# A change to a kernel

A Trainium2 kernel in Tile for eight cores. Each change is traced through the code before it is run; then its result is given, and at the end why.

## The inputs

From the reference program:

~~~python
D_MODEL = 1024
BATCH = 1
SEQ = 256
DEPTH = 2
D_FF = 2816
NORM_EPS = 1e-6
HY_WIDTH = D_MODEL // 4
HY_ORDER = 2
HY_SHORT = 3
HY_BANDS = 16
HY_EMB = 1 + 2 * HY_BANDS
HY_FILTER_HIDDEN = 64
HY_FAST_DECAY_PCT = 0.3
HY_SLOW_DECAY_PCT = 1.5
HY_DECAY_TARGET = 1e-2
HY_DECAY_SHIFT = 0.0
HY_IN = (HY_ORDER + 1) * HY_WIDTH
MLA_HEADS = 4
MLA_QK_NOPE = 128
MLA_QK_ROPE = 64
MLA_V_HEAD = 128
MLA_Q_LORA = D_MODEL // 4
MLA_KV_LORA = D_MODEL // 8
MLA_WIDTH = MLA_HEADS * MLA_V_HEAD
ROPE_BASE = 10000.0
Q_BLOCK = 128
GLA_HEADS = 4
GLA_WIDTH = D_MODEL // 4
GLA_KEY = GLA_WIDTH // 2
GLA_DK = GLA_KEY // GLA_HEADS
GLA_DV = GLA_WIDTH // GLA_HEADS
GLA_GATE_RANK = 16
GLA_GATE_NORM = 16.0
GLA_CHUNK = 64
MIX_WIDTH = HY_WIDTH + MLA_WIDTH + GLA_WIDTH
IN_SPLITS = (HY_IN, MLA_Q_LORA, MLA_KV_LORA, MLA_QK_ROPE, GLA_KEY, GLA_KEY, GLA_WIDTH, GLA_GATE_RANK, GLA_GATE_RANK, GLA_WIDTH)
IN_WIDTH = sum(IN_SPLITS)
kernel_name = 'hybrid_hyena_mla_gla_macaron_encoder'
~~~

The reference program's inputs, by name, type and shape, before any split over the cores:

~~~text
x: bfloat16 [1, 256, 1024]
ffn1_norm: bfloat16 [2, 1024]
ffn1_w_gate: bfloat16 [2, 1024, 2816]
ffn1_w_up: bfloat16 [2, 1024, 2816]
ffn1_w_down: bfloat16 [2, 2816, 1024]
mix_norm: bfloat16 [2, 1024]
w_in: bfloat16 [2, 1024, 2016]
hy_conv_w: bfloat16 [2, 3, 768]
hy_conv_b: bfloat16 [2, 768]
hy_filt_w1: bfloat16 [2, 33, 64]
hy_filt_b1: bfloat16 [2, 64]
hy_filt_freq1: bfloat16 [2, 64]
hy_filt_w2: bfloat16 [2, 64, 64]
hy_filt_b2: bfloat16 [2, 64]
hy_filt_freq2: bfloat16 [2, 64]
hy_filt_w3: bfloat16 [2, 64, 1024]
hy_skip: bfloat16 [2, 2, 256]
hy_out_norm: bfloat16 [2, 256]
mla_q_norm: bfloat16 [2, 256]
mla_w_uq: bfloat16 [2, 256, 768]
mla_kv_norm: bfloat16 [2, 128]
mla_w_ukv: bfloat16 [2, 128, 1024]
mla_out_norm: bfloat16 [2, 512]
gla_w_gate_fwd: bfloat16 [2, 16, 128]
gla_b_gate_fwd: bfloat16 [2, 128]
gla_w_gate_bwd: bfloat16 [2, 16, 128]
gla_b_gate_bwd: bfloat16 [2, 128]
gla_head_norm: bfloat16 [2, 64]
w_out: bfloat16 [2, 1024, 1024]
ffn2_norm: bfloat16 [2, 1024]
ffn2_w_gate: bfloat16 [2, 1024, 2816]
ffn2_w_up: bfloat16 [2, 1024, 2816]
ffn2_w_down: bfloat16 [2, 2816, 1024]
final_norm: bfloat16 [1024]
~~~

## The kernel

This version passes the check below. Parts that the changes do not touch are left out, as marked.

~~~python
import math
import numpy as np
import ml_dtypes
import concourse.bass as bass
from concourse import mybir
BF = mybir.dt.bfloat16
F32 = mybir.dt.float32
H16 = mybir.dt.float16
A = mybir.AluOpType
AF = mybir.ActivationFunctionType
AX = mybir.AxisListType
RG = [list(range(8))]
EPS = 1e-6
ALL8 = ("core_a", "core_b", "hbm")
LNEXP = "natural_log_exp_and_others"
SILU = "silu_and_others"
S = 256
TWO = {"XG", "ST", "xs", "xg", "g1", "s1", "u1", "sq", "st", "Rb", "h0", "h1", "h2"}
CH = ((0, 128), (128, 128), (256, 96))
def input_shard_spec():
    return {
        "ffn1_w_gate": (None, None, ALL8),
        "ffn1_w_up": (None, None, ALL8),
        "ffn1_w_down": (None, None, ALL8),
        "ffn2_w_gate": (None, None, ALL8),
        "ffn2_w_up": (None, None, ALL8),
        "ffn2_w_down": (None, None, ALL8),
        "w_out": (None, None, ALL8),
        "mla_w_uq": (None, None, ("core_a", "core_b")),
        "mla_w_ukv": (None, None, ("core_a", "core_b")),
    }
def _consts():
# ... lines 33 to 38 left out
    F = np.concatenate([fa, fb], 1)
    tile_rows = lambda m: m.reshape(-1, 128, m.shape[1]).transpose(1, 0, 2).reshape(128, -1)
    s = np.arange(256)
    TF = (s[:, None] <= s[None, :]) / 16.0
    TB = (s[:, None] >= s[None, :]) / 16.0
# ... lines 44 to 59 left out
    BIG = 30000.0
# ... lines 61 to 69 left out
    for T in range(2):
# ... lines 71 to 81 left out
        X = slice(128 * (1 - T), 128 * (1 - T) + 128)
# ... lines 83 to 107 left out
    a2 = (2.0 * math.pi * pos / 256)[:, None] * bands[None, :]
# ... lines 109 to 113 left out
    wp = win.reshape(2, 128, 8, 32).transpose(2, 1, 0, 3).reshape(8, 128, 64)
# ... lines 115 to 126 left out
class Ref:
    def __init__(self, base, chain=()):
        self.base, self.chain = base, chain
    def __getitem__(self, k):
        return Ref(self.base, self.chain + (("i", (k,), {}),))
    def _call(self, name, a, k):
        return Ref(self.base, self.chain + ((name, a, k),))
    def rearrange(self, *a, **k):
        return self._call("rearrange", a, k)
    def unsqueeze(self, *a, **k):
        return self._call("unsqueeze", a, k)
    def to_broadcast(self, *a, **k):
        return self._call("to_broadcast", a, k)
    def region(self):
        if self.chain and self.chain[0][0] == "i":
            k = self.chain[0][1][0]
            return k if isinstance(k, tuple) else (k,)
        return ()
    def resolve(self):
        x = self.base.get()
        for name, a, k in self.chain:
            x = x[a[0]] if name == "i" else getattr(x, name)(*a, **k)
        return x
class Cell:
    def __init__(self, real=None, dt=None):
        self.real, self.dt, self.ops, self.writes = real, dt, [], []
        self.psum = dt is not None
    def get(self):
        return self.real
def _span(i):
    if isinstance(i, int):
        return i, i + 1
    if isinstance(i, slice) and i.step is None:
        if all(v is None or isinstance(v, int) for v in (i.start, i.stop)):
            return i.start or 0, 1 << 30 if i.stop is None else i.stop
    return 0, 1 << 30
def _overlap(a, b):
    for i, j in zip(a, b):
        (a0, a1), (b0, b1) = _span(i), _span(j)
        if a1 <= b0 or b1 <= a0:
            return False
    return True
class Node:
    def __init__(self, idx, eng):
        self.idx, self.eng, self.calls, self.deps, self.cells, self.hooks, self.done = idx, eng, [], set(), [], [], False
        self.names = []
class Recorder:
    def __init__(self, engines, new_bank):
        self.engines, self.new_bank = engines, new_bank
        self.nodes, self.brk, self.count = [], True, 0
    def engine(self, name):
        return RecEngine(self, name)
    def add(self, eng, method, args, kw):
        outs = [v for k, v in kw.items() if k == "accum_out"]
        ins = [v for k, v in kw.items() if k not in ("accum_out", "out") and isinstance(v, Ref)]
# ... lines 182 to 218 left out
    def __init__(self, rec, name):
        self.rec, self.name = rec, name
    def __getattr__(self, method):
        return lambda *a, **k: self.rec.add(self.name, method, a, k)
ORDER = (
# ... lines 224 to 240 left out
PAD = (
# ... lines 242 to 244 left out
LOG = []
def kernel(tc, ins, outs):
    nc = tc.nc
    V, AC, PE, PL = nc.vector, nc.scalar, nc.tensor, nc.gpsimd
    pid = nc.partition_id()
    T = pid & 1
# ... lines 251 to 255 left out
    FH = {}
    def ld(**kw):
        if FH.get("hold") is not None:
            FH["hold"].append(kw)
            return None
        issued.append(nc.sync.dma_start(**kw))
        return issued[-1]
# ... lines 263 to 269 left out
    ):
        banks = [None] * 7
        turn = [0]
        def bank_tile(b, dt):
            return pp.tile([128, 512 if dt == F32 else 1024], dt, name=f"ps{b}", tag=f"ps{b}", bufs=1)
        def ps(dt=F32):
            turn[0] = (turn[0] + 1) % 7
            return bank_tile(turn[0], dt)
        def at(shape, dt, name, **kw):
            kw.setdefault("bufs", 2 if name in TWO else 1)
            return ap.tile(shape, dt, name=name, tag=name, **kw)
        xt = wp.tile([128, 2, 1024], BF, name="xt")
        for t in range(2):
            (ld, ld2)[t](out=xt[:, t, :], in_=ins["x"][0, t * 128 : t * 128 + 128, :])
        xo = wp.tile([128, 2, 128], BF, name="xo")
        cb = wp.tile([128, 896], BF, name="cb")
        ld2(out=cb[:, 0:128], in_=cb_d[:, 0:128])
        ident = cb[:, 0:128]
        Fm = wp.tile([128, 2, 512], H16, name="Fm")
        Gb = wp.tile([128, 2, 256], H16, name="Gb")
        cs = wp.tile([24, 896], BF, name="cs")
        GS = cs[0:4, 0:128]
        SEL = cs[:, 128:640].rearrange("p (c m) -> p c m", c=4)
        def cum(d, H, c0, n):
            return cb[:, bass.ds(c0 + (256 + 384 * d - 128 * H), n)]
        g0 = wp.tile([128, 8], BF, name="g0")
        ld2(out=g0[:], in_=ins["ffn1_norm"][0].rearrange("(k p) -> p k", p=128))
        ld(out=xo[:], in_=ins["x"][0, :, bass.ds(pid * 128, 128)].rearrange("(t p) d -> p t d", p=128))
        def load_gu(nm, l):
            wg = wp.tile([128, 8, 352], BF, name=f"{nm}g{l}", tag="wg", bufs=2)
            wu = wp.tile([128, 8, 352], BF, name=f"{nm}u{l}", tag="wu", bufs=2)
            for half in range(2):
                k = slice(4 * half, 4 * half + 4)
                r = slice(512 * half, 512 * half + 512)
                ld(out=wg[:, k, :], in_=ins[nm + "_w_gate"][l, r, :].rearrange("(k p) c -> p k c", p=128))
                ld(out=wu[:, k, :], in_=ins[nm + "_w_up"][l, r, :].rearrange("(k p) c -> p k c", p=128))
            return wg, wu
        def load_d(nm, l, parts=(0, 1, 2), wd=None):
            if wd is None:
                wd = wp.tile([128, 3, 8, 128], BF, name=f"{nm}d{l}", tag="wd", bufs=2)
            src = ins[nm + "_w_down"][l].rearrange("(R f) c -> f R c", R=8)
            for c in parts:
                c0, n = CH[c]
                ld(out=wd[0:n, c, :, :], in_=src[c0 : c0 + n])
            return wd
# ... lines 315 to 319 left out
        def cols2(nm, name, sl=None, n=128, p0=0):
            v = wp.tile([128, 2], BF, name=name)
            src = ins[nm][:, sl] if sl is not None else ins[nm][:, :]
            ld(out=v[p0 : p0 + n, :], in_=src.rearrange("l p -> p l"))
            for l in range(2):
                mixw[l][name] = v[:, l : l + 1]
        def load_filt():
            w1 = wp.tile([33, 2, 64], BF, name="fw1")
            nc.gpsimd.dma_start(out=w1[:], in_=ins["hy_filt_w1"][:, :, :].rearrange("l a b -> a l b"))
            w2 = wp.tile([128, 64], BF, name="fw2")
            nc.gpsimd.dma_start(out=w2[:], in_=ins["hy_filt_w2"][:, :, :].rearrange("l a b -> (l a) b"))
            bfv = wp.tile([128, 4], BF, name="fb")
            for j, nm in enumerate(("hy_filt_b1", "hy_filt_freq1", "hy_filt_b2", "hy_filt_freq2")):
                nc.gpsimd.dma_start(out=bfv[:, j : j + 1], in_=ins[nm][:, :].rearrange("l a -> (l a)").unsqueeze(1))
            return w1, w2, bfv
        def load_small_a():
            cols2("mix_norm", "mix_g", own)
            cols2("mla_kv_norm", "kv_g")
            qg = wp.tile([128, 2, 2], BF, name="qg")
            ld(out=qg[:], in_=ins["mla_q_norm"][:, :].rearrange("l (k p) -> p l k", p=128))
            wuq = wp.tile([128, 2, 2, 192], BF, name="wuq")
            ld(out=wuq[:].rearrange("p l k c -> p (l k) c"), in_=ins["mla_w_uq"][:, :, :].rearrange("l (k p) c -> p (l k) c", p=128))
            wukv = wp.tile([128, 2, 256], BF, name="wukv")
            ld(out=wukv[:], in_=ins["mla_w_ukv"][:, :, :].rearrange("l p c -> p l c"))
            wz = wp.tile([33, 2, 64], BF, name="wz")
# ... lines 345 to 352 left out
        def load_conv():
            cw = wp.tile([96, 2, 3], BF, name="cw")
            cbi = wp.tile([96, 2], BF, name="cbi")
            for j in range(3):
                sl = bass.ds(pid * 32 + j * 256, 32)
                for l in range(2):
                    nc.gpsimd.dma_start(out=cw[32 * j : 32 * j + 32, l, :], in_=ins["hy_conv_w"][l, :, sl].rearrange("a b -> b a"))
                nc.gpsimd.dma_start(out=cbi[32 * j : 32 * j + 32, :], in_=ins["hy_conv_b"][:, sl].rearrange("l b -> b l"))
            for l in range(2):
                mixw[l].update(cw=cw[:, l, :], cb=cbi[:, l : l + 1])
        def load_small_b():
            hg = wp.tile([64, 2], BF, name="hg")
            for j in range(2):
                ld(out=hg[32 * j : 32 * j + 32, :], in_=ins["hy_out_norm"][:, own32].rearrange("l p -> p l"))
            cols2("mla_out_norm", "mo_g", bass.ds(hd * 128, 128))
            cols2("gla_head_norm", "gh_g", None, 64, 64)
            cols2("ffn2_norm", "f2_g", own)
            nx = wp.tile([128, 2], BF, name="nx")
            ld(out=nx[:, 0:1], in_=ins["ffn1_norm"][1, own].unsqueeze(1))
            ld(out=nx[:, 1:2], in_=ins["final_norm"][own].unsqueeze(1))
            for l in range(2):
                mixw[l].update(hy_g=hg[:, l : l + 1], nx_g=nx[:, l : l + 1])
        def mix_cols(l):
            wi = ins["w_in"][l]
            cols = lambda c0, n: wi[:, c0 : c0 + n].rearrange("(k p) c -> p k c", p=128)
            dcols = lambda e, n: wi[:, bass.ds(e, n)].rearrange("(k p) c -> p k c", p=128)
            return cols, dcols
        def load_mix_a(l):
            cols, dcols = mix_cols(l)
            wH = wp.tile([128, 8, 96], BF, name=f"wH{l}")
            for j in range(3):
                ld(out=wH[:, :, 32 * j : 32 * j + 32], in_=dcols(pid * 32 + 256 * j, 32))
            wA = wp.tile([128, 8, 128], BF, name=f"wA{l}")
            V.memset(wA[:, :, 32:64], 0.0)
            ld(out=wA[:, :, 0:32], in_=cols(1728, 32))
            ld(out=wA[:, :, 64:128], in_=dcols(hd * 64 + 1760, 64))
            mixw[l].update(wA=wA, wH=wH)
        def load_mix_b(l, parts=(0, 1, 2, 3)):
            wi = ins["w_in"][l]
            wM = mixw[l]["wM"] if "wM" in mixw[l] else wp.tile([128, 8, 512], BF, name=f"wM{l}")
            for j in parts:
                ld(out=wM[:, 2 * j : 2 * j + 2, 0:448], in_=wi[256 * j : 256 * j + 256, 768:1216].rearrange("(k p) c -> p k c", p=128))
            mixw[l]["wM"] = wM
        def load_mix_c(l):
            cols, dcols = mix_cols(l)
            wQ = wp.tile([128, 8, 128], BF, name=f"wQ{l}")
            wK = wp.tile([128, 8, 128], BF, name=f"wK{l}")
            ld(out=wQ[:, :, 0:32], in_=dcols(hd * 32 + 1216, 32))
            ld(out=wK[:, :, 0:32], in_=dcols(hd * 32 + 1344, 32))
            wV = wp.tile([128, 8, 64], BF, name=f"wV{l}")
            ld(out=wV[:], in_=dcols(hd * 64 + 1472, 64))
            mixw[l].update(wQ=wQ, wK=wK, wV=wV)
        def load_wo(l):
            w = mixw[l]
            wo = ins["w_out"][l]
            woM = wp.tile([128, 4, 128], BF, name=f"woM{l}")
            ld(out=woM[:], in_=wo[256:768, :].rearrange("(h p) c -> p h c", p=128))
            woX = wp.tile([128, 8, 128], BF, name=f"woX{l}")
            for j in range(2):
                ld(out=woX[32 * j : 32 * j + 32, :, :], in_=wo[0:256, :].rearrange("(R p) c -> p R c", p=32))
            ld(out=woX[64:128, 0:4, :], in_=wo[768:1024, :].rearrange("(h p) c -> p h c", p=64))
            w.update(woM=woM, woX=woX)
        fw1, fw2, fbv = load_filt()
        zt = wp.tile([33, 256], F32, name="zt")
# ... lines 417 to 419 left out
        fw3 = wp.tile([128, 4, 32], BF, name="fw3")
        for l in range(2):
            ld(out=fw3[64 * l : 64 * l + 64], in_=ins["hy_filt_w3"][l].rearrange("h (j c) -> h j c", j=4)[:, :, own32])
        sk = wp.tile([1, 2, 2, 32], BF, name="sk")
        ld(out=sk[:], in_=ins["hy_skip"][:, :, own32].unsqueeze(0))
        wnd = wp.tile([128, 2, 32], F32, name="wnd")
# ... lines 426 to 432 left out
        ctt = wp.tile([128, 528], BF, name="ctt")
        cnt = wp.tile([4, 768], BF, name="cnt")
        MK = ctt[:, 0:512]
        RC = ctt[:, 512:528].rearrange("p (h d g) -> p h d g", h=2, d=2)
        NQ = cnt[:, 0:256].rearrange("p (d t) -> p d t", d=2)
        NK = cnt[:, 256:768].rearrange("p (d t) -> p d t", d=2)
        cft = wp.tile([128, 516], H16, name="cft")
        COSQ, SINQ, CSK, GST = cft[:, 0:128], cft[:, 128:256], cft[:, 256:512], cft[:, 512:516]
        def load_late():
# ... lines 442 to 445 left out
            ld(out=cnt[:], in_=cn_d[bass.ds(T, 1)].rearrange("a p c -> p (a c)"))
            FH["hold"] = small = []
            load_small_b()
            FH["hold"] = big = []
            load_mix_c(0)
            load_wo(0)
            FH["hold"] = None
            while big or small:
                for q in (big, small):
                    if q:
                        ld(**q.pop(0))
        def later(gate, f, *a):
            n0 = len(issued)
            r = f(*a)
            dep = mybir.DependencyInfo(mybir.DependencyClass.Sync, mybir.DependencyReason.DATA)
            tc.add_manual_dep(issued[n0].ins, gate.ins.name, dep, reason="load window")
            return r
        g0f = wp.tile([128, 8], F32, name="g0f")
        V.tensor_copy(g0f[:], g0[:])
        zb = wp.tile([128, 512], BF, name="zb")
        V.memset(zb[:], 0.0)
        pwarm = pw.tile([128, 512], F32, name="pwarm")
        def warm(n, cols=512):
            mm = None
            for _ in range(n):
                mm = PE.matmul(pwarm[:, 0:cols], lhsT=zb[:, 0:128], rhs=zb[:, 0:cols], start=True, stop=True)
            return mm
        identh = wp.tile([128, 128], H16, name="identh")
        V.tensor_copy(identh[:], ident)
        ones = wp.tile([128, 4], BF, name="ones")
        V.memset(ones[:, 0:1], 1.0)
        V.memset(ones[:, 1:2], 1.0 / 1024)
        V.memset(ones[:, 2:3], 1.0 / 256)
        onesb = wp.tile([128, 3, 128], BF, name="onesb")
# ... lines 480 to 482 left out
        epst = wp.tile([128, 3], F32, name="epst")
# ... lines 484 to 486 left out
        st3 = wp.tile([128, 2, 3], BF, name="st3")
# ... lines 488 to 490 left out
        V.memset(st3[:, 1, 2:3], 1.0)
        def rsqrt(out, src, tmp, scale=1.0, bias=None):
            FH["ln"] = AC.activation(tmp, src, AF.Ln, scale=scale, bias=epst[0 : tmp.shape[0], 0:1] if bias is None else bias)
            AC.activation(out, tmp, AF.Exp, scale=-0.5)
        AC.preload_act_table_set(LNEXP)
        ss4 = at([128, 2, 2], F32, "ss4")
        for half in range(2):
            for j in range(2):
                src, acc = xt[:, half, j * 512 : j * 512 + 512], ss4[:, half, j : j + 1]
                junk = ps()
                if j:
                    AC.activation(junk[:], src, AF.Square, accum_out=acc)
                else:
                    V.scalar_tensor_tensor(junk[:], src, 1.0, src, op0=A.mult, op1=A.mult, accum_out=acc)
        ss0 = at([128, 2], F32, "ss0")
        V.reduce_sum(ss0[:], ss4[:], axis=AX.X)
        ln0 = at([128, 2], F32, "ln0")
        rs0 = at([128, 2], F32, "rs0")
        rsqrt(rs0[:], ss0[:], ln0[:], scale=1.0 / 1024)
        AC.preload_act_table_set(SILU)
        XG = at([128, 8, S], H16, "XG")
        xtn = ap.tile([128, 2, 1024], H16, name="xtn", tag="YG", bufs=1)
        for half in range(2):
            for kk in (0, 512):
                V.tensor_scalar(xtn[:, half, kk : kk + 512], xt[:, half, kk : kk + 512], rs0[:, half : half + 1], None, op0=A.mult)
        for half in range(2):
            hs = slice(half * 128, half * 128 + 128)
            for kk in range(0, 8, 4):
                p = ps(H16)
                for k in range(kk, kk + 4):
                    PE.transpose(p[:, (k - kk) * 128 : (k - kk) * 128 + 128], xtn[:, half, k * 128 : k * 128 + 128], identh[:])
                if kk == 0:
                    V.tensor_tensor(
                        XG[:, kk : kk + 4, hs],
                        p[:, 0:512].rearrange("p (k t) -> p k t", k=4),
                        g0[:, kk : kk + 4].unsqueeze(2).to_broadcast([128, 4, 128]),
                        op=A.mult,
                    )
                else:
                    for k in range(kk, kk + 4):
                        AC.activation(XG[:, k, hs], p[:, (k - kk) * 128 : (k - kk) * 128 + 128], AF.Copy, scale=g0f[:, k : k + 1])
        xs = at([128, S], F32, "xs")
        p = ps(BF)
        for half in range(2):
            PE.transpose(p[:, half * 128 : half * 128 + 128], xo[:, half, :], ident)
        V.tensor_copy(xs[:], p[:, 0:256])
        def make_rb(pM, scale):
            tmp = at([128, S], F32, "lnM")
            Rb = at([128, S], F32, "Rb")
            rsqrt(Rb[:], pM[:, 0:S], tmp[:], scale=scale)
            return Rb
        def hilo_stat_mm(ST):
            pM = ps()
            PE.matmul(pM[:, 0:S], lhsT=onesb[0:8, 0, :], rhs=ST[:], start=True, stop=True)
            return pM
        def x_exchange(xg, xs, fill=None, nwarm=5, pre=0):
            XG = at([128, 8, S], BF, "XG")
            ST = at([8, S], BF, "ST")
            sq = at([128, S], BF, "sq")
            AC.activation(sq[:], xs[:], AF.Square)
            warm(pre)
            pst = ps()
            PE.matmul(pst[0:1, 0:S], lhsT=ones[:, 0:1], rhs=sq[:], start=True, stop=True)
            st = at([1, S], BF, "st")
            FH["st"] = V.tensor_copy(st[:], pst[0:1, 0:S])
            with tc.collective(replica_groups=RG, shared_outs=[XG[:], ST[:]], sems=2) as cc:
                s0, s1 = cc.sems
                cc.remote_dma_broadcast_einops(XG[:], xg[:], remote_sem=s0, repeat="R p f -> S p R f")
                cc.remote_dma_broadcast_einops(ST[:], st[:], remote_sem=s1, repeat="R p f -> S (R p) f")
                cc.wait_inc(s0, 16, acquire=[XG[:]])
                cc.wait_inc(s1, 16, acquire=[ST[:]])
            if fill is not None:
                fill()
            warm(nwarm)
            return XG, ST
        def ffn(XG, pM, mscale, wgu, wd, xs, gain, fills={}, win=None):
            wg, wu = wgu
            if pM is not None:
                Rb = make_rb(pM, mscale)
                AC.preload_act_table_set(SILU)
            if "p" in fills:
                fills["p"]()
            HG = at([128, 3, 8, S], BF, "HG", bufs=1)
            hs = []
            for c, (c0, n) in enumerate(CH):
                pg, pu = ps(), ps()
                for k in range(8):
                    PE.matmul(pg[0:n, 0:S], lhsT=wg[:, k, c0 : c0 + n], rhs=XG[:, k, :], start=(k == 0), stop=(k == 7))
                for k in range(8):
                    PE.matmul(pu[0:n, 0:S], lhsT=wu[:, k, c0 : c0 + n], rhs=XG[:, k, :], start=(k == 0), stop=(k == 7))
                s1 = at([128, S], F32, "s1")
                h = at([128, S], BF, f"h{c}")
                if pM is None:
                    AC.activation(s1[0:n, :], pg[0:n, 0:S], AF.Silu)
                    V.tensor_tensor(h[0:n, :], pu[0:n, 0:S], s1[0:n, :], op=A.mult)
                else:
                    g1 = at([128, S], F32, "g1")
                    V.tensor_tensor(g1[0:n, :], pg[0:n, 0:S], Rb[0:n, :], op=A.mult)
                    AC.activation(s1[0:n, :], g1[0:n, :], AF.Silu)
                    u1 = at([128, S], F32, "u1")
                    V.tensor_tensor(u1[0:n, :], s1[0:n, :], Rb[0:n, :], op=A.mult)
                    V.tensor_tensor(h[0:n, :], pu[0:n, 0:S], u1[0:n, :], op=A.mult)
                hs.append(h)
                if c in fills:
                    fills[c]()
            AC.preload_act_table_set(LNEXP)
            pd = ps()
            with tc.collective(replica_groups=RG, shared_outs=[HG[:, 0], HG[:, 1], HG[0:96, 2]], sems=3) as cc:
                for c, (c0, n) in enumerate(CH):
                    cc.remote_dma_broadcast_einops(HG[0:n, c], hs[c][0:n, :], remote_sem=cc.sems[c], repeat="R p f -> S p R f")
                for c, (c0, n) in enumerate(CH):
                    cc.wait_inc(cc.sems[c], 16, acquire=[HG[0:n, c]])
            xgp = at([128, S], F32, "xgp")
            V.tensor_scalar(xgp[:], xs[:], gain[:, 0:1], None, op0=A.mult)
            hg = at([128, 1], F32, "hgain")
            V.tensor_scalar(hg[:], gain[:, 0:1], 0.5, None, op0=A.mult)
            for c, (c0, n) in enumerate(CH):
                if c == 2 and "d1" in fills:
                    fills["d1"]()
                if c:
                    warm(2 if c == 1 else 1)
                for r in range(8):
                    mm = PE.matmul(
                        pd[:, 0:S], lhsT=wd[0:n, c, r, :], rhs=HG[0:n, c, r, :], start=(c == 0 and r == 0), stop=(c == 2 and r == 7)
                    )
                    if c == 1 and r == 0 and win is not None:
                        later(mm, win)
            xg = at([128, S], BF, "xg")
            V.scalar_tensor_tensor(xg[:], pd[:, 0:S], hg[:, 0:1], xgp[:], op0=A.mult, op1=A.add)
            xn = at([128, S], F32, "xs")
            V.scalar_tensor_tensor(xn[:], pd[:, 0:S], 0.5, xs[:], op0=A.mult, op1=A.add)
            return xn, xg
        TWO_PI = 2.0 * math.pi
        MAGIC = 12582912.0
        def sin_layer(pz, b, fr, name):
            a = at([128, S], F32, "fa")
            V.tensor_scalar(a[:], pz, b, fr, op0=A.add, op1=A.mult)
            n1 = at([128, S], F32, "fn")
            V.tensor_scalar(n1[:], a[:], 1.0 / TWO_PI, MAGIC, op0=A.mult, op1=A.add)
            n2 = at([128, S], F32, "fn2")
            V.tensor_scalar(n2[:], n1[:], MAGIC, None, op0=A.subtract)
            r = at([128, S], F32, "fn")
            V.scalar_tensor_tensor(r[:], n2[:], -TWO_PI, a[:], op0=A.mult, op1=A.add)
            r2 = at([128, S], F32, "fa")
            V.tensor_scalar(r2[:], r[:], 3.1415925, -3.1415925, op0=A.min, op1=A.max)
            return r2
        def sin_act(r2, name):
            o = at([128, S], F32, name)
            AC.activation(o[:], r2[:], AF.Sin)
            return o
        def filters_prep():
            w1 = at([33, 128], F32, "f1")
            V.tensor_copy(w1[:], fw1[:].rearrange("p a b -> p (a b)"))
            w2 = at([128, 128], F32, "f2")
            V.memset(w2[:], 0.0)
            for l in range(2):
                V.tensor_copy(w2[64 * l : 64 * l + 64, 64 * l : 64 * l + 64], fw2[64 * l : 64 * l + 64, :])
            w3 = at([128, 128], F32, "f3")
            V.tensor_copy(w3[:], fw3[:].rearrange("p a b -> p (a b)"))
            FH.update(w1=w1, w2=w2, w3=w3)
        def filters_hidden1():
            p1 = ps()
            PE.matmul(p1[:, 0:S], lhsT=FH["w1"][:], rhs=zt[:], start=True, stop=True)
            FH["a1"] = sin_layer(p1[:, 0:S], fbv[:, 0:1], fbv[:, 1:2], "fh1")
        def filters_hidden2():
            FH["h1"] = sin_act(FH["a1"], "fh1")
            p2 = ps()
            PE.matmul(p2[:, 0:S], lhsT=FH["w2"][:], rhs=FH["h1"][:], start=True, stop=True)
            FH["h2"] = sin_act(sin_layer(p2[:, 0:S], fbv[:, 2:3], fbv[:, 3:4], "fh2"), "fh2")
        def filters_taps():
            h2, w3 = FH["h2"], FH["w3"]
            h = at([128, 2, 2, 4, 32], F32, "hflt")
            for l in range(2):
                p3 = ps()
                rows = slice(64 * l, 64 * l + 64)
                for H in range(2):
                    PE.matmul(p3[:, H * 128 : H * 128 + 128], lhsT=h2[rows, H * 128 : H * 128 + 128], rhs=w3[rows, :], start=True, stop=True)
                for H in range(2):
                    V.tensor_tensor(
                        h[:, H, l],
                        p3[:, H * 128 : H * 128 + 128].rearrange("p (a c) -> p a c", a=4),
                        wnd[:, H, :].unsqueeze(1).to_broadcast([128, 4, 32]),
                        op=A.mult,
                    )
            hv = h[:].rearrange("p h l (o d) c -> p h (l o) d c", d=2)
            V.memset(hv[0:1, 0, :, 1, :], 0.0)
            V.tensor_tensor(hv[0:1, 0, :, 0, :], hv[0:1, 0, :, 0, :], sk[:].rearrange("p l o c -> p (l o) c"), op=A.add)
            hsum = at([128, 2, 4, 32], H16, "hsum")
            hdif = at([128, 2, 4, 32], H16, "hdif")
            for H in range(2):
                V.tensor_tensor(hsum[:, H], hv[:, H, :, 0, :], hv[:, H, :, 1, :], op=A.add)
                V.tensor_tensor(hdif[:, H], hv[:, H, :, 0, :], hv[:, H, :, 1, :], op=A.subtract)
            FH.update(hsum=hsum, hdif=hdif)
        def filters_spectra():
            hsum, hdif = FH["hsum"], FH["hdif"]
            V.tensor_copy(Gb[:], Fm[:, :, 256:512])
            V.memset(Gb[:, :, 0:1], 0.0)
            V.tensor_copy(Gb[0:1, 0, :], cs[0:1, 640:896])
            pk = ps()
            for i in range(4):
                src = hsum if i < 2 else hdif
                for H in range(2):
                    PE.matmul(
                        pk[:, i * 128 : i * 128 + 128],
                        lhsT=Fm[:, H, i * 128 : i * 128 + 128],
                        rhs=src[:, H].rearrange("p a b -> p (a b)"),
                        start=(H == 0),
                        stop=(H == 1),
                    )
            pn = ps()
            for H in range(2):
                PE.matmul(
                    pn[0:1, 0:128],
                    lhsT=Fm[:, H, 256:257],
                    rhs=hsum[:, H].rearrange("p a b -> p (a b)"),
                    start=(H == 0),
                    stop=(H == 1),
                )
            K4 = wp.tile([128, 4, 2, 2, 2, 32], F32, name="K4")
            pkv = pk[:].rearrange("p (i a c) -> p a i c", i=4, a=4)
            sc = 2.0 / 512
            AC.activation(K4[:, :, 1, 1], pkv[:, :, 0:2], AF.Copy, scale=sc)
            AC.activation(K4[:, :, 1, 0], pkv[:, :, 2:4], AF.Copy, scale=sc)
            AC.activation(K4[:, :, 0, 0], pkv[:, :, 0:2], AF.Copy, scale=sc)
            AC.activation(K4[:, :, 0, 1], pkv[:, :, 2:4], AF.Copy, scale=-sc)
            V.memset(K4[0:1, :, 1, 0, 0, :], 0.0)
            V.memset(K4[0:1, :, 0, 1, 0, :], 0.0)
            AC.activation(K4[0:1, :, 0, 0, 0, :], pkv[0:1, :, 0, :], AF.Copy, scale=0.5 * sc)
            V.tensor_scalar(
                K4[0:1, :, 1, 1, 0, :], pn[0:1, 0:128].rearrange("p (a c) -> p a c", a=4), 0.5 * sc, None, op0=A.mult
            )
            FH["K4"] = K4
        def prep_mix(l):
            w = mixw[l]
            cwf = wp.tile([96, 2], F32, name=f"cwf{l}")
            V.tensor_copy(cwf[:, 0:1], w["cw"][:, 1:2])
            V.tensor_copy(cwf[:, 1:2], w["cb"][:, 0:1])
            w["cwf"] = cwf
            qa = wp.tile([128, 2, 2, 128], BF, name=f"qa{l}")
            raw = w["wuq_raw"]
            for j in range(2):
                V.tensor_copy(qa[:, :, 0, 64 * j : 64 * j + 64], raw[:, :, 128:192])
                V.tensor_copy(qa[:, :, 1, 64 * j : 64 * j + 32], raw[:, :, 160:192])
                V.tensor_copy(qa[:, :, 1, 64 * j + 32 : 64 * j + 64], raw[:, :, 128:160])
            w["qa"] = qa
        outer_at, outer_ps = at, ps
        def mixers(l, XG, ST, xs, gain):
# ... lines 738 to 743 left out
            def new_bank(dt):
                age = lambda b: (-1, (b - turn0) % 7) if owner[b] is None else (max(n.seq for n in owner[b].ops), 0)
                free = [b for b in range(7) if owner[b] is None or all(n.done for n in owner[b].ops)]
                turn[0] = min(free, key=age)
                return bank_tile(turn[0], dt)
            rec = Recorder({"DVE": nc.vector, "ACT": nc.scalar, "PE": nc.tensor, "POOL": nc.gpsimd}, None)
            def new_cell_bank(cell):
                cell.real = new_bank(cell.dt)
                owner[turn[0]] = cell
            rec.new_bank, rec.warm = new_cell_bank, warm
            V, AC, PE, PL = rec.engine("DVE"), rec.engine("ACT"), rec.engine("PE"), rec.engine("POOL")
            live_at, live_ps = outer_at, outer_ps
            def at_(shape, dt, name, **kw):
                return Ref(Cell(real=live_at(shape, dt, name, **kw)))
            def ps(dt=F32):
                return Ref(Cell(dt=dt))
# ... lines 760 to 763 left out
            def proj(lhs, n, rhs=None, N=S):
                p = ps()
                for k in range(8):
                    PE.matmul(p[0:n, 0:N], lhsT=lhs(k), rhs=XG[:, k, :] if rhs is None else rhs(k), start=(k == 0), stop=(k == 7))
                return p
            def abs_exp_ln(src, n, p0, nm):
                a = at_([128, n], F32, nm + "a")
                AC.activation(a[p0:128, :], src, AF.Abs)
                e = at_([128, n], F32, nm + "e")
                AC.activation(e[p0:128, :], a[p0:128, :], AF.Exp, scale=-1.0)
                ll = at_([128, n], F32, nm + "l")
                AC.activation(ll[p0:128, :], e[p0:128, :], AF.Ln, bias=1.0)
                return ll
            def dft(rhs):
                pU = ps()
                for i in range(4):
                    for H in range(2):
                        PE.matmul(
                            pU[:, i * 32 : i * 32 + 32], lhsT=Fm[:, H, i * 128 : i * 128 + 128], rhs=rhs(H), start=(H == 0), stop=(H == 1)
                        )
                return pU
            def spectrum(pU, o):
                pr = at_([128, 2, 128], F32, f"pr{o}")
                V.tensor_tensor(
                    pr[:],
                    pU[:, 0:128].unsqueeze(1).to_broadcast([128, 2, 128]),
                    K4[:, 2 * l + o].rearrange("p r a f c -> p r (a f c)"),
                    op=A.mult,
                )
                Y = at_([128, 2, 64], BF, f"Yf{o}")
                V.tensor_tensor(Y[:], pr[:, :, 0:64], pr[:, :, 64:128], op=A.add)
                return Y[:].rearrange("p r (f c) -> p (r f) c", f=2)
            def idft(Yv):
                py = ps()
                for H in range(2):
                    for i in range(4):
                        PE.matmul(
                            py[:, H * 32 : H * 32 + 32], lhsT=Fm[:, i, H * 128 : H * 128 + 128] if i < 2 else Gb[:, i - 2, H * 128 : H * 128 + 128], rhs=Yv[:, i, :], start=(i == 0), stop=(i == 3)
                        )
                return py[:, 0:64].rearrange("p (h c) -> p h c", h=2)
# ... lines 804 to 823 left out
            def start_loads(gate):
                if l == 0:
                    gu[0, 2] = load_gu("ffn2", 0)
                    gu[1, 1] = load_gu("ffn1", 1)
                else:
                    later(gate, load_wo, 1)
                    gu[1, 2] = load_gu("ffn2", 1)
                    dn[1, 2] = load_d("ffn2", 1)
# ... lines 832 to 848 left out
            EM = at_([128, S], F32, "EM")
# ... lines 850 to 863 left out
            CSR = at_([128, S], F32, "CSR")
# ... lines 865 to 1062 left out
            YG = at([128, 8, S], BF, "YG", bufs=1)
            YS = at([24, 128], BF, "YS", bufs=1)
            with tc.collective(replica_groups=RG, shared_outs=[YG[:], YS[:]], sems=2) as cc:
                s0, s1 = cc.sems
                cc.remote_dma_broadcast_einops(YG[:], yt[:], remote_sem=s0, repeat="R p f -> S p R f")
                cc.remote_dma_broadcast_einops(YS[:], sty[:], remote_sem=s1, repeat="R p f -> S (R p) f")
                cc.wait_inc(s0, 16, acquire=[YG[:]])
                cc.wait_inc(s1, 16, acquire=[YS[:]])
            gate = warm(4)
            if l == 0:
# ... lines 1073 to 1078 left out
            RS = at([128, 512], F32, "RS")
# ... lines 1080 to 1095 left out
            for h in range(4):
                PE.matmul(pm_[:, 0:S], lhsT=w["woM"][:, h, :], rhs=YG[:, 2 * h : 2 * h + 2, 0:128], start=(h == 0), stop=(h == 3))
            warm(5)
            gainf = at([128, 1], F32, "gainf")
            V.tensor_copy(gainf[:], gain[:, 0:1])
            x1 = at([128, S], F32, "x1")
            V.tensor_tensor(x1[:], pg_[:, 0:S], xs[:], op=A.add)
            t1 = at([128, S], F32, "t1")
            for H in range(2):
                hs_ = slice(H * 128, H * 128 + 128)
                V.tensor_tensor(t1[:, hs_], ph2[H][:, 0:128], RS[:, hs_], op=A.mult)
            V.tensor_tensor(t1[:], t1[:], x1[:], op=A.add)
            t2 = at([128, S], F32, "t2")
            V.tensor_tensor(t2[:], pm_[:, 0:S], RS[:, S : 2 * S], op=A.mult)
            t1g = at([128, S], F32, "t1g")
            AC.activation(t1g[:], t1[:], AF.Copy, scale=gainf[:, 0:1])
            xg = at([128, S], BF, "xg")
            V.scalar_tensor_tensor(xg[:], t2[:], gain[:, 0:1], t1g[:], op0=A.mult, op1=A.add)
            xn = at([128, S], F32, "xs")
            V.tensor_tensor(xn[:], t1[:], t2[:], op=A.add)
            return xn, xg
        def d11_first():
            dn[1, 1] = load_d("ffn1", 1, (0,))
        for l in range(2):
            w = mixw[l]
            if l == 0:
                fills = {"p": filters_prep, 1: filters_hidden1, 2: lambda: (filters_hidden2(), prep_mix(0)), "d1": filters_taps}
                xs, xg = ffn(XG, None, 1.0, gu[0, 1], dn[0, 1], xs, w["mix_g"], fills)
            else:
                XG, ST = x_exchange(xg, xs, lambda: (later(FH["st"], load_d, "ffn1", 1, (1, 2), dn[1, 1]), load_mix_b(1, (0, 1))), pre=4)
                xs, xg = ffn(XG, hilo_stat_mm(ST), 1.0, gu[1, 1], dn[1, 1], xs, w["mix_g"], win=lambda: load_mix_b(1, (2, 3)))
            XG, ST = x_exchange(xg, xs, (lambda: (later(FH["st"], load_late), filters_spectra())) if l == 0 else (lambda: prep_mix(1)), 2 if l == 0 else 5, pre=4)
            xs, xg = mixers(l, XG, ST, xs, w["f2_g"])
            XG, ST = x_exchange(xg, xs, (lambda: (later(FH["st"], load_mix_a, 1), load_mix_c(1))) if l == 0 else None)
            xs, xg = ffn(XG, hilo_stat_mm(ST), 1.0, gu[l, 2], dn[l, 2], xs, w["nx_g"], win=d11_first if l == 0 else None)
        pf = ps(BF)
        for H in range(2):
            PE.transpose(pf[:, H * 128 : H * 128 + 128], xg[:, H * 128 : H * 128 + 128], ident)
        fx = at([128, 2, 128], BF, "fx")
        V.tensor_copy(fx[:].rearrange("p a b -> p (a b)"), pf[:, 0:S])
        sq = at([128, S], BF, "sq")
        AC.activation(sq[:], xs[:], AF.Square)
        pst = ps()
        PE.matmul(pst[0:1, 0:S], lhsT=ones[:, 0:1], rhs=sq[:], start=True, stop=True)
        st = at([1, S], BF, "st")
        V.tensor_copy(st[:], pst[0:1, 0:S])
        FX = wp.tile([128, 2, 8, 128], BF, name="FX")
        ST = at([8, S], BF, "ST")
        with tc.collective(replica_groups=RG, shared_outs=[FX[:], ST[:]], sems=2) as cc:
            s0, s1 = cc.sems
            cc.remote_dma_broadcast_einops(FX[:], fx[:], remote_sem=s0, repeat="R p t f -> S p t R f")
            cc.remote_dma_broadcast_einops(ST[:], st[:], remote_sem=s1, repeat="R p f -> S (R p) f")
            cc.wait_inc(s0, 16, acquire=[FX[:]])
            cc.wait_inc(s1, 16, acquire=[ST[:]])
        pc = ps()
        for H in range(2):
# ... lines 1152 to 1156 left out
        of = wp.tile([128, 2, 1024], BF, name="of")
# ... lines 1158 to 1161 left out
~~~

## The check

Each version is built for the chip and then run in the instruction-level simulator with its race detector on. The run must end, and the outputs must be finite and agree with the reference within bounds. A version can fail by a data race, a semaphore race, a deadlock, NaN or inf, wrong values, a read of memory that it has not written, or a refusal by the build. The simulator fills memory that was never written with NaN and refuses most reads of bytes that still belong to an earlier tile. Tile gives a tile its slot at its first write; tiles of one tag take their slots in the order in which the code first writes them, while other ready work may be reordered; a deadlock over slots is found when the kernel is built.

## Change 1, to the kernel above

~~~diff
--- before.py
+++ after.py
@@ -460,8 +460,6 @@
             dep = mybir.DependencyInfo(mybir.DependencyClass.Sync, mybir.DependencyReason.DATA)
             tc.add_manual_dep(issued[n0].ins, gate.ins.name, dep, reason="load window")
             return r
-        g0f = wp.tile([128, 8], F32, name="g0f")
-        V.tensor_copy(g0f[:], g0[:])
         zb = wp.tile([128, 512], BF, name="zb")
         V.memset(zb[:], 0.0)
         pwarm = pw.tile([128, 512], F32, name="pwarm")
@@ -470,8 +468,6 @@
             for _ in range(n):
                 mm = PE.matmul(pwarm[:, 0:cols], lhsT=zb[:, 0:128], rhs=zb[:, 0:cols], start=True, stop=True)
             return mm
-        identh = wp.tile([128, 128], H16, name="identh")
-        V.tensor_copy(identh[:], ident)
         ones = wp.tile([128, 4], BF, name="ones")
         V.memset(ones[:, 0:1], 1.0)
         V.memset(ones[:, 1:2], 1.0 / 1024)
@@ -493,47 +489,70 @@
             FH["ln"] = AC.activation(tmp, src, AF.Ln, scale=scale, bias=epst[0 : tmp.shape[0], 0:1] if bias is None else bias)
             AC.activation(out, tmp, AF.Exp, scale=-0.5)
         AC.preload_act_table_set(LNEXP)
+        warm(8)
+        g0f = wp.tile([128, 8], F32, name="g0f")
+        V.tensor_copy(g0f[:], g0[:])
+        XG = at([128, 8, S], BF, "XG")
         ss4 = at([128, 2, 2], F32, "ss4")
-        for half in range(2):
-            for j in range(2):
-                src, acc = xt[:, half, j * 512 : j * 512 + 512], ss4[:, half, j : j + 1]
-                junk = ps()
-                if j:
-                    AC.activation(junk[:], src, AF.Square, accum_out=acc)
-                else:
-                    V.scalar_tensor_tensor(junk[:], src, 1.0, src, op0=A.mult, op1=A.mult, accum_out=acc)
+        junks = ap.tile([128, 2, 2, 512], BF, name="junks", tag="YG", bufs=1)
+        def square_sum(eng, half, j):
+            src, acc = xt[:, half, j * 512 : j * 512 + 512], ss4[:, half, j : j + 1]
+            junk = junks[:, half, j, :]
+            if eng is AC:
+                AC.activation(junk, src, AF.Square, accum_out=acc)
+            else:
+                V.scalar_tensor_tensor(junk, src, 1.0, src, op0=A.mult, op1=A.mult, accum_out=acc)
+        def xpose(half, kk):
+            p = ps(BF)
+            for k in range(kk, kk + 4):
+                PE.transpose(p[:, (k - kk) * 128 : (k - kk) * 128 + 128], xt[:, half, k * 128 : k * 128 + 128], ident)
+            return p
+        def evac(eng, p, half, kk):
+            hs = slice(half * 128, half * 128 + 128)
+            if eng is AC:
+                for k in range(kk, kk + 4):
+                    AC.activation(XG[:, k, hs], p[:, (k - kk) * 128 : (k - kk) * 128 + 128], AF.Copy, scale=g0f[:, k : k + 1])
+            else:
+                V.tensor_tensor(
+                    XG[:, kk : kk + 4, hs],
+                    p[:, 0:512].rearrange("p (k t) -> p k t", k=4),
+                    g0[:, kk : kk + 4].unsqueeze(2).to_broadcast([128, 4, 128]),
+                    op=A.mult,
+                )
+        square_sum(AC, 1, 0)
+        p10, p14, p00, p04 = xpose(1, 0), xpose(1, 4), xpose(0, 0), xpose(0, 4)
+        evac(V, p10, 1, 0)
+        evac(AC, p14, 1, 4)
+        evac(V, p00, 0, 0)
+        evac(V, p04, 0, 4)
+        square_sum(AC, 0, 0)
+        square_sum(V, 1, 1)
+        square_sum(AC, 0, 1)
+        identh = wp.tile([128, 128], H16, name="identh")
+        V.tensor_copy(identh[:], ident)
         ss0 = at([128, 2], F32, "ss0")
         V.reduce_sum(ss0[:], ss4[:], axis=AX.X)
         ln0 = at([128, 2], F32, "ln0")
         rs0 = at([128, 2], F32, "rs0")
         rsqrt(rs0[:], ss0[:], ln0[:], scale=1.0 / 1024)
         AC.preload_act_table_set(SILU)
-        XG = at([128, 8, S], H16, "XG")
-        xtn = ap.tile([128, 2, 1024], H16, name="xtn", tag="YG", bufs=1)
+        xs = at([128, S], F32, "xs")
+        onesf = ap.tile([128, 128], F32, name="onesf", tag="t2", bufs=1)
+        PL.memset(onesf[:], 1.0)
+        dg = ap.tile([128, 2, 128], F32, name="dg", tag="t1g", bufs=1)
         for half in range(2):
-            for kk in (0, 512):
-                V.tensor_scalar(xtn[:, half, kk : kk + 512], xt[:, half, kk : kk + 512], rs0[:, half : half + 1], None, op0=A.mult)
-        for half in range(2):
-            hs = slice(half * 128, half * 128 + 128)
-            for kk in range(0, 8, 4):
-                p = ps(H16)
-                for k in range(kk, kk + 4):
-                    PE.transpose(p[:, (k - kk) * 128 : (k - kk) * 128 + 128], xtn[:, half, k * 128 : k * 128 + 128], identh[:])
-                if kk == 0:
-                    V.tensor_tensor(
-                        XG[:, kk : kk + 4, hs],
-                        p[:, 0:512].rearrange("p (k t) -> p k t", k=4),
-                        g0[:, kk : kk + 4].unsqueeze(2).to_broadcast([128, 4, 128]),
-                        op=A.mult,
-                    )
-                else:
-                    for k in range(kk, kk + 4):
-                        AC.activation(XG[:, k, hs], p[:, (k - kk) * 128 : (k - kk) * 128 + 128], AF.Copy, scale=g0f[:, k : k + 1])
-        xs = at([128, S], F32, "xs")
-        p = ps(BF)
-        for half in range(2):
-            PE.transpose(p[:, half * 128 : half * 128 + 128], xo[:, half, :], ident)
-        V.tensor_copy(xs[:], p[:, 0:256])
+            V.tensor_scalar(dg[:, half, :], ident, rs0[:, half : half + 1], None, op0=A.mult)
+        def first_rb():
+            pR = ps()
+            PE.matmul(pR[:, 0:S], lhsT=onesf[:], rhs=dg[:].rearrange("p a b -> p (a b)"), start=True, stop=True)
+            Rb = at([128, S], F32, "Rb")
+            V.tensor_copy(Rb[:], pR[:, 0:S])
+            return Rb
+        def first_xs():
+            p = ps(BF)
+            for half in range(2):
+                PE.transpose(p[:, half * 128 : half * 128 + 128], xo[:, half, :], ident)
+            V.tensor_copy(xs[:], p[:, 0:256])
         def make_rb(pM, scale):
             tmp = at([128, S], F32, "lnM")
             Rb = at([128, S], F32, "Rb")
@@ -572,24 +591,31 @@
                 fills["p"]()
             HG = at([128, 3, 8, S], BF, "HG", bufs=1)
             hs = []
+            def gu_mm(p, wt, c, ks):
+                c0, n = CH[c]
+                for k in ks:
+                    PE.matmul(p[0:n, 0:S], lhsT=wt[:, k, c0 : c0 + n], rhs=XG[:, k, :], start=(k == 0), stop=(k == 7))
+            first = pM is None
+            if first:
+                PG, PU = [ps() for _ in CH], [ps() for _ in CH]
+                for c in range(3):
+                    gu_mm(PG[c], wg, c, range(4))
+                Rb = first_rb()
+                for c in range(3):
+                    gu_mm(PU[c], wu, c, range(4))
+                fills["k"]()
             for c, (c0, n) in enumerate(CH):
-                pg, pu = ps(), ps()
-                for k in range(8):
-                    PE.matmul(pg[0:n, 0:S], lhsT=wg[:, k, c0 : c0 + n], rhs=XG[:, k, :], start=(k == 0), stop=(k == 7))
-                for k in range(8):
-                    PE.matmul(pu[0:n, 0:S], lhsT=wu[:, k, c0 : c0 + n], rhs=XG[:, k, :], start=(k == 0), stop=(k == 7))
+                pg, pu = (PG[c], PU[c]) if first else (ps(), ps())
+                gu_mm(pg, wg, c, range(4 if first else 0, 8))
+                gu_mm(pu, wu, c, range(4 if first else 0, 8))
                 s1 = at([128, S], F32, "s1")
                 h = at([128, S], BF, f"h{c}")
-                if pM is None:
-                    AC.activation(s1[0:n, :], pg[0:n, 0:S], AF.Silu)
-                    V.tensor_tensor(h[0:n, :], pu[0:n, 0:S], s1[0:n, :], op=A.mult)
-                else:
-                    g1 = at([128, S], F32, "g1")
-                    V.tensor_tensor(g1[0:n, :], pg[0:n, 0:S], Rb[0:n, :], op=A.mult)
-                    AC.activation(s1[0:n, :], g1[0:n, :], AF.Silu)
-                    u1 = at([128, S], F32, "u1")
-                    V.tensor_tensor(u1[0:n, :], s1[0:n, :], Rb[0:n, :], op=A.mult)
-                    V.tensor_tensor(h[0:n, :], pu[0:n, 0:S], u1[0:n, :], op=A.mult)
+                g1 = at([128, S], F32, "g1")
+                V.tensor_tensor(g1[0:n, :], pg[0:n, 0:S], Rb[0:n, :], op=A.mult)
+                AC.activation(s1[0:n, :], g1[0:n, :], AF.Silu)
+                u1 = at([128, S], F32, "u1")
+                V.tensor_tensor(u1[0:n, :], s1[0:n, :], Rb[0:n, :], op=A.mult)
+                V.tensor_tensor(h[0:n, :], pu[0:n, 0:S], u1[0:n, :], op=A.mult)
                 hs.append(h)
                 if c in fills:
                     fills[c]()
@@ -600,6 +626,8 @@
                     cc.remote_dma_broadcast_einops(HG[0:n, c], hs[c][0:n, :], remote_sem=cc.sems[c], repeat="R p f -> S p R f")
                 for c, (c0, n) in enumerate(CH):
                     cc.wait_inc(cc.sems[c], 16, acquire=[HG[0:n, c]])
+            if first:
+                first_xs()
             xgp = at([128, S], F32, "xgp")
             V.tensor_scalar(xgp[:], xs[:], gain[:, 0:1], None, op0=A.mult)
             hg = at([128, 1], F32, "hgain")
@@ -648,15 +676,19 @@
             w3 = at([128, 128], F32, "f3")
             V.tensor_copy(w3[:], fw3[:].rearrange("p a b -> p (a b)"))
             FH.update(w1=w1, w2=w2, w3=w3)
+        def filters_p1():
+            FH["p1"] = ps()
+            PE.matmul(FH["p1"][:, 0:S], lhsT=FH["w1"][:], rhs=zt[:], start=True, stop=True)
         def filters_hidden1():
-            p1 = ps()
-            PE.matmul(p1[:, 0:S], lhsT=FH["w1"][:], rhs=zt[:], start=True, stop=True)
-            FH["a1"] = sin_layer(p1[:, 0:S], fbv[:, 0:1], fbv[:, 1:2], "fh1")
+            FH["a1"] = sin_layer(FH["p1"][:, 0:S], fbv[:, 0:1], fbv[:, 1:2], "fh1")
         def filters_hidden2():
             FH["h1"] = sin_act(FH["a1"], "fh1")
             p2 = ps()
             PE.matmul(p2[:, 0:S], lhsT=FH["w2"][:], rhs=FH["h1"][:], start=True, stop=True)
-            FH["h2"] = sin_act(sin_layer(p2[:, 0:S], fbv[:, 2:3], fbv[:, 3:4], "fh2"), "fh2")
+            FH["a2"] = sin_layer(p2[:, 0:S], fbv[:, 2:3], fbv[:, 3:4], "fh2")
+        def filters_h2():
+            FH["h2"] = sin_act(FH["a2"], "fh2")
+            prep_mix(0)
         def filters_taps():
             h2, w3 = FH["h2"], FH["w3"]
             h = at([128, 2, 2, 4, 32], F32, "hflt")
@@ -675,14 +707,15 @@
             hv = h[:].rearrange("p h l (o d) c -> p h (l o) d c", d=2)
             V.memset(hv[0:1, 0, :, 1, :], 0.0)
             V.tensor_tensor(hv[0:1, 0, :, 0, :], hv[0:1, 0, :, 0, :], sk[:].rearrange("p l o c -> p (l o) c"), op=A.add)
+            FH["hv"] = hv
+        def filters_spectra():
+            hv = FH["hv"]
             hsum = at([128, 2, 4, 32], H16, "hsum")
             hdif = at([128, 2, 4, 32], H16, "hdif")
             for H in range(2):
                 V.tensor_tensor(hsum[:, H], hv[:, H, :, 0, :], hv[:, H, :, 1, :], op=A.add)
                 V.tensor_tensor(hdif[:, H], hv[:, H, :, 0, :], hv[:, H, :, 1, :], op=A.subtract)
             FH.update(hsum=hsum, hdif=hdif)
-        def filters_spectra():
-            hsum, hdif = FH["hsum"], FH["hdif"]
             V.tensor_copy(Gb[:], Fm[:, :, 256:512])
             V.memset(Gb[:, :, 0:1], 0.0)
             V.tensor_copy(Gb[0:1, 0, :], cs[0:1, 640:896])
@@ -1119,7 +1152,7 @@
         for l in range(2):
             w = mixw[l]
             if l == 0:
-                fills = {"p": filters_prep, 1: filters_hidden1, 2: lambda: (filters_hidden2(), prep_mix(0)), "d1": filters_taps}
+                fills = {"p": filters_prep, "k": filters_p1, 0: filters_hidden1, 1: filters_hidden2, 2: filters_h2, "d1": filters_taps}
                 xs, xg = ffn(XG, None, 1.0, gu[0, 1], dn[0, 1], xs, w["mix_g"], fills)
             else:
                 XG, ST = x_exchange(xg, xs, lambda: (later(FH["st"], load_d, "ffn1", 1, (1, 2), dn[1, 1]), load_mix_b(1, (0, 1))), pre=4)
~~~

### Trace

1. Hunks in order.
 - `g0f` and `identh` are created later, still in `wp`.
 - The prologue hunk adds `warm(8)` (bank `pwarm`). `XG` becomes BF. `junks` takes tag "YG". `square_sum`, `xpose` and `evac` replace the old loops. `onesf` takes tag "t2", `dg` takes "t1g", and `first_rb` and `first_xs` are new.
 - In `ffn`, `gu_mm` splits k into 0..3 and 4..7 when `first`, with six banks open. Scaling by `Rb` applies on every call.
 - `first_xs()` runs after the collective block.
 - `filters_p1` and `filters_h2` are split out, and `hsum`/`hdif` move into `filters_spectra` through `FH["hv"]`.
 - The `fills` keys are now "p", "k", 0, 1, 2, "d1".

2. Prologue names and first writes. `warm(8)` reads `zb`, whose `V.memset(zb[:], 0.0)` still stands before it. `g0f` is copied from `g0` before `evac(AC, p14, 1, 4)` reads it as `scale`. `identh` has no printed reader left in the prologue and is written before `ffn` and the mixers. `PL` is bound to `nc.gpsimd` at the top, and the memset target `onesf` is in SBUF, so the rule against GpSimd touching PSUM is not met.

3. Are all four elements of `ss4` written? The calls are (AC,1,0), (AC,0,0), (V,1,1), (AC,0,1), that is [1,0], [0,0], [1,1], [0,1]. All four are covered before `V.reduce_sum(ss0[:], ss4[:], axis=AX.X)`. The accumulators are F32; only the discarded `junks` output is BF. The four junk regions [half, j] are disjoint, so the two engines share no bytes there. Both SBUF inputs of the V form are the same `src`, so they start in one quadrant.

4. Transposes. Input `xt` is BF, `ident` BF and output `ps(BF)`, matching the Trainium skill's PSUM page: a transpose writes the input dtype uncast. Each writes 128 even, unit-step columns at offsets 0, 128, 256, 384, so 2-byte pairs fill aligned words. Turns: `turn` starts at 0, so p10=ps1, p14=ps2, p00=ps3, p04=ps4. `evac` for half 1 writes XG columns 128..255 for k 0..3 (V) and 4..7 (AC); half 0 writes 0..127 for k 0..3 and 4..7 (V). All of XG is written. V takes one PSUM input plus `g0` from SBUF, which is legal.

5. Is the arithmetic the same? XG now holds x·g0 without the row scale. `dg[p, half, t]` is `ident` times `rs0[p, half]`, nonzero only at p=t. With `onesf` all 1.0, pR[m, half*128+t] = rs0[t, half], the right token order. Then g1 = pg·Rb, s1 = Silu(g1), u1 = s1·Rb, h = pu·u1. That gives Silu(Rb·pg)·(Rb·pu), the normalised product. XG is rounded to BF where it was H16, but the weights are BF and the later ffn calls take a BF `XG`, so the rounding is of the size already carried.

6. Banks in the first `ffn`. PG = ps5, ps6, ps0 and PU = ps1, ps2, ps3. PU[0] waits for the p10 evacuation, PU[1] for p14, PU[2] for p00; none of these waits on anything in `ffn`. `first_rb` takes ps4, free after p04 is evacuated. Next, `fills["k"]()` calls `ps()` and gets ps5 again, which is PG[0]'s bank, while PG[0] has only k 0..3.

7. Does that eighth tile deadlock or damage PG[0]? The p1 matmul is p1's first write, so it needs slot ps5, released only after all accessors of PG[0]: matmuls k 4..7 and `V.tensor_tensor(g1[0:n, :], pg[0:n, 0:S], Rb[0:n, :], op=A.mult)` at c=0. Does any of those need p1? The matmuls need `wg` and XG; the multiply needs Rb, hence pR, hence `dg` and `onesf`. None reads p1. p1's only reader is `filters_hidden1`, in fill 0, after c=0's work. The code puts p1 earlier on PE than k 4..7, but PG[0]'s slot is already held, so those matmuls are ready work and may go ahead of the waiting p1. Tag order PG[0] then p1 is kept. There is no cycle; p1 is merely late. Its `start=True` clears the bits of ps5 only after PG[0] has been read.

8. The six open groups each sit in a bank of their own. The PSUM page says `first_mm` clears only the bank written, so the `start` of PU[0] leaves PG[0]'s partial sums alone. For c=0: k 0..3 with start at k=0, then k 4..7 with stop at 7. When not `first`, `range(0, 8)` reproduces the old loop.

9. Later banks. Fill 1 makes p2 = ps6 (PG[1], last read at c=1). `pd` = ps0 (PG[2], read at c=2). `first_xs` = ps1 (PU[0], read). `filters_taps` takes ps2 and ps3 (PU[1], PU[2], read). Each earlier tile has all its accessors earlier in the code. Afterwards `pst` = ps4, `pk` = ps5 (p1 read by then), `pn` = ps6. The mixers' bank start depends on partly unseen lines, but Tile's slots still order each reuse.

10. Sin scratch, tags "fa", "fn", "fn2" with one slot each. Hidden1: a(fa), n1(fn), n2(fn2), r(fn) after n1's read, r2(fa) after a's read. Hidden2 issues Sin on a1, freeing fa, before the second a is written. `FH["a2"]` holds fa until `filters_h2`; nothing takes fa between. `FH["h2"]` exists by "d1". Sin now falls between two Silus; earlier it also ran between the SILU and LNEXP preloads, and the ScalarE page says the compiler puts a load before any activation that needs one.

11. Is `xs` read before it is written? The only reader at l=0 is `xgp`, directly after `if first: first_xs()`. The closure names the kernel's `xs`, which is rebound only when `ffn` returns, so the tile written is the one passed in. `xn`, of the same tag, is first written later, in code order.

12. Tag reuse. `junks` is 2·2·512·2 = 4096 bytes, equal to `xtn` and to YG. `dg` is 1024 bytes, equal to t1g; `onesf` is 512 under t2's 1024. SBUF does not grow. `onesf` and `dg` are last read by pR, far ahead of t2 and t1g. YG is a collective destination, and its slot was preceded by `xtn` before; `junks` ends at the squares, before `ss0`.

13. `FH["hv"]` is a view of `hflt`, set in `filters_taps` and read in `filters_spectra`, which runs as the fill of the next `x_exchange`. `hsum` and `hdif` are now locals used by the matmuls below them. No printed line reuses tag "hflt".

14. Weighing. The riskiest new access is p1's matmul into ps5 while PG[0] is half accumulated; it is closed because PG[0]'s remaining accessors, ending at the c=0 `g1` multiply, depend on nothing of p1. What is left is a scheduler that would not pass over the waiting matmul, or a builder check on the BF junk output. No certain fault was found; the forecast is a pass.

Verdict before the run: it passes the check (chance of passing: 85 in 100).

### Result

The version deadlocked.

~~~text
concourse.bass_interp.DeadlockException: Deadlock detected!
Tile up_1378 (needed by I-1446, InstMemset from kernel.py::210) is waiting for a slot of tag 'up' (without tag= or offset=, a tile's tag is its name) of pool 'ap' (bufs=1); all of that tag's slots are held by up_562.
Tile gg_1379 (needed by I-1456, InstMemset from kernel.py::210) is waiting for a slot of tag 'gg' (without tag= or offset=, a tile's tag is its name) of pool 'ap' (bufs=1); all of that tag's slots are held by gg_563.
Tile ps5_329 (needed by I-330, InstMatmult from kernel.py::681) is waiting for a slot of tag 'ps5' (without tag= or offset=, a tile's tag is its name) of pool 'pp' (bufs=1); all of that tag's slots are held by ps5_295.
If the tiles on a line above must be live at the same time, raise bufs= for their tag or give some of them another tag.
Core 0, ins I-331, InstMatmult from kernel.py::597 deadlocked waiting for instruction I-330, InstMatmult from kernel.py::681 to start in instruction I-331
Core 0, ins I-332, InstMatmult from kernel.py::597 deadlocked waiting for instruction I-331, InstMatmult from kernel.py::597 to start in instruction I-332
Core 0, ins I-333, InstMatmult from kernel.py::597 deadlocked waiting for instruction I-332, InstMatmult from kernel.py::597 to start in instruction I-333
Core 0, ins I-342, InstTensorTensor from kernel.py::614 deadlocked waiting for instruction I-334, InstMatmult from kernel.py::597 to complete in instruction I-342
Core 0, ins I-343, InstActivation from kernel.py::615 deadlocked waiting for instruction I-342, InstTensorTensor from concourse/ke
~~~

## Trying a fix

Steps 6 and 7 of the trace found ps5_329, p1's tile, behind ps5_295, PG[0], but step 7 let PE pass over it. The message denies that: I-331 waits for I-330 to start, and I-342, the `g1` multiply that would free ps5, needs I-334. p1 must have a bank freed by earlier PE work: pR's ps4.

~~~diff
--- before.py
+++ after.py
@@ -678,5 +678,5 @@
             FH.update(w1=w1, w2=w2, w3=w3)
         def filters_p1():
-            FH["p1"] = ps()
+            FH["p1"] = bank_tile(turn[0], F32)
             PE.matmul(FH["p1"][:, 0:S], lhsT=FH["w1"][:], rhs=zt[:], start=True, stop=True)
         def filters_hidden1():
~~~

When `fills["k"]()` runs, `turn[0]` is 4, so p1 follows pR in ps4 and waits only for the copy into `Rb`, which needs no later matmul. The turn does not advance: p2 takes ps5, `pd` ps6, `first_xs` ps0 and the taps ps1 and ps2, each read out by then. The `up` and `gg` lines are likely mere followers of the stall. The remaining risk is a hidden fault in the mixers or in the values. Chance of passing: 84 in 100.

The patched version passed the check.

The pass confirms that p1 can share `ps4` after `pR`, and bears out the forecast's likely reading of `up` and `gg`, which rests on left-out lines; the patched version was not run on a chip. The patch cures the fault for the check. "waits only for the copy" holds for the slot: p1 also reads `zt[:]` and `w1`. Every k 4..7 matmul now stands behind that copy; moving p1 into `filters_hidden1`, with `ps()` again, would take only c=0's matmuls out from behind it, since p1 would then wait for c=0's `g1` multiply, which reads `Rb`, and the matmuls of c=1 and c=2 would follow p1.

## Why change 1 failed

The rule that decides the case shows in the message: where `tc.manual_schedule` lists PE, as in this kernel, a matmul waits for the one written before it on PE to start, even where they write different tiles. Where PE's order is fixed in this way, a tile that reuses a bank therefore must not be written on PE ahead of the matmuls that finish the bank's old group. Before the change, `filters_hidden1` allocated p1 as fill 1, after c=1's groups were complete and read.

On a chip. The build stops while the instructions are being ordered, so no program exists and nothing reaches a chip.

The trace in hindsight. Step 7 went wrong. It found the right pair and then wrote that k 4..7 "are ready work and may go ahead of the waiting p1". That passing-over was assumed, not shown. The step itself noted that p1 stands earlier on PE; the printed order is `fills["k"]()` followed by `gu_mm(pg, wg, c, range(4 if first else 0, 8))`. Its test asked only whether PG[0]'s remaining accessors read p1's data, and left out the engine-order edge. The Trainium skill's TensorE page says that the engine keeps matmuls in program order, with only LDWEIGHTS pulled ahead; that describes the chip and not the ordering at the build, where the message itself supplies the edge. Step 6's bank numbers were right: eight tiles on seven banks, the eighth landing on 5.

Step 9's claim that every earlier tile has all its accessors earlier in the code is true of the tiles it lists, but it was never applied to p1, the one tile that breaks it. Its bank numbers describe the failing version; in the patched version the turn is one lower from p2 on. Step 14 repeated step 7's error when it called the p1 risk closed; it then named this scheduler doubt and still forecast a pass. Step 11 was also wrong to call `xgp` the only reader of `xs` at l=0, since the `xn` line reads `xs[:]` too; that read comes after `first_xs()`, so the step's conclusion stands.

To carry over. When a change splits accumulation groups across a rotating set of PSUM tiles, count the tiles to the wrap-around. Where `tc.manual_schedule` lists PE, check for a tile that reuses a bank that the matmuls finishing the old group, and any matmul that the old tile's readers depend on, are written before its first matmul on TensorE, since sharing no data does not let them pass it there.
